# Second RMS norm of the prompt rows: one batched reciprocal-root round for blocks 1 to 3, on ScalarE and VectorE

A Trainium2 kernel in raw Bass, reviewed for correctness before it was run.

## The reference

~~~python
import math
import jax, jax.numpy as jnp
from jax import lax
import numpy as np
D_MODEL = 1024
BATCH = 1
SEQ = 512
DEPTH = 1
DEC_BATCH = 8
DEC_SEQ = 1
PAST_LEN = 4096
PAGE_SIZE = 128
MLA_HEADS = 8
MLA_NOPE = 64
MLA_ROPE = 32
MLA_V = 64
KV_RANK = 128
ROPE_THETA = 10000.0
FOX_HEADS = 8
FOX_DIM = 64
D_MIX = MLA_HEADS * MLA_V + FOX_HEADS * FOX_DIM
Q_BLOCK = 128
SPLITS = (MLA_HEADS * MLA_NOPE, MLA_HEADS * MLA_ROPE, KV_RANK, MLA_ROPE,
          FOX_HEADS * FOX_DIM, FOX_HEADS * FOX_DIM, FOX_HEADS * FOX_DIM, FOX_HEADS)
D_IN_PROJ = MLA_HEADS * (MLA_NOPE + MLA_ROPE) + KV_RANK + MLA_ROPE + 3 * FOX_HEADS * FOX_DIM + FOX_HEADS
PEER_HEADS = 8
PEER_KEYS = 128
PEER_EXPERTS = PEER_KEYS * PEER_KEYS
PEER_DKEY = 256
PEER_TOPK = 16
PEER_BLOCK = 128
NORM_EPS = 1e-6
NEG_INF = -1e30
kernel_name = 'hybrid_mla_fox_peer_step'
def rmsnorm(x, g):
    x32 = x.astype(jnp.float32)
    y = x32 * lax.rsqrt(jnp.mean(x32 * x32, axis=-1, keepdims=True) + NORM_EPS)
    return (y * g.astype(jnp.float32)).astype(x.dtype)
def rope(x, pos):
    half = MLA_ROPE // 2
    inv = jnp.power(ROPE_THETA, -jnp.arange(half, dtype=jnp.float32) / half)
    ang = pos.astype(jnp.float32)[:, None] * inv
    if x.ndim == 4:
        ang = ang[:, None, :]
    cos, sin = jnp.cos(ang), jnp.sin(ang)
    x32 = x.astype(jnp.float32)
    x1, x2 = x32[..., :half], x32[..., half:]
    return jnp.concatenate([x1 * cos - x2 * sin, x1 * sin + x2 * cos], axis=-1).astype(x.dtype)
def causal_block_attention(q_parts, k_parts, v, q_pos, k_pos, scale, c_q=None, c_k=None):
    B, T, H, _ = q_parts[0].shape
    qb = min(Q_BLOCK, T)
    nb = T // qb
    def blocks(a):
        return jnp.swapaxes(a.reshape((B, nb, qb) + a.shape[2:]), 0, 1)
    xs = (tuple(blocks(q) for q in q_parts), q_pos.reshape(nb, qb))
    if c_q is not None:
        xs = xs + (blocks(c_q),)
        ck = jnp.transpose(c_k, (0, 2, 1))[:, :, None, :]
    def one_block(args):
        qs, pos = args[0], args[1]
        s = None
        for qi, ki in zip(qs, k_parts):
            spec = 'bqhd,bsd->bhqs' if ki.ndim == 3 else 'bqhd,bshd->bhqs'
            term = jnp.einsum(spec, qi, ki, preferred_element_type=jnp.float32)
            s = term if s is None else s + term
        s = s * scale
        if c_q is not None:
            s = s + jnp.transpose(args[2].astype(jnp.float32), (0, 2, 1))[..., None] - ck
        mask = k_pos[None, :] <= pos[:, None]
        s = jnp.where(mask[None, None], s, NEG_INF)
        p = jax.nn.softmax(s, axis=-1)
        return jnp.einsum('bhqs,bshd->bqhd', p.astype(v.dtype), v)
    out = lax.map(one_block, xs)
    return jnp.swapaxes(out, 0, 1).reshape(B, T, H, v.shape[-1])
def token_mixers(xn, past, w_in, b_forget, g_q_nope, g_q_pe, g_ckv, g_k_pe, w_ukv, g_k_nope,
                 g_fox_q, g_fox_k, g_out_mla, g_out_fox, w_o):
    B, T, _ = xn.shape
    n_past = 0 if past is None else past[0].shape[1]
    pos = n_past + jnp.arange(T, dtype=jnp.int32)
    proj = jnp.einsum('btd,de->bte', xn, w_in)
    split_points = np.cumsum(SPLITS)[:-1].tolist()
    q_nope, q_pe, ckv, kpe, fq, fk, fv, f_logit = jnp.split(proj, split_points, axis=-1)
    q_nope = rmsnorm(q_nope.reshape(B, T, MLA_HEADS, MLA_NOPE), g_q_nope)
    q_pe = rope(rmsnorm(q_pe.reshape(B, T, MLA_HEADS, MLA_ROPE), g_q_pe), pos)
    ckv = rmsnorm(ckv, g_ckv)
    kpe = rope(rmsnorm(kpe, g_k_pe), pos)
    fq = rmsnorm(fq.reshape(B, T, FOX_HEADS, FOX_DIM), g_fox_q)
    fk = rmsnorm(fk.reshape(B, T, FOX_HEADS, FOX_DIM), g_fox_k)
    fv = fv.reshape(B, T, FOX_HEADS, FOX_DIM)
    logf = jax.nn.log_sigmoid((f_logit + b_forget).astype(jnp.float32))
    if past is None:
        ckv_all, kpe_all, fk_all, fv_all, logf_all = ckv, kpe, fk, fv, logf
    else:
        p_ckv, p_kpe, p_fk, p_fv, p_logf = past
        ckv_all = jnp.concatenate([p_ckv, ckv], axis=1)
        kpe_all = jnp.concatenate([p_kpe, kpe], axis=1)
        fk_all = jnp.concatenate([p_fk, fk], axis=1)
        fv_all = jnp.concatenate([p_fv, fv], axis=1)
        logf_all = jnp.concatenate([p_logf.astype(jnp.float32), logf], axis=1)
    S = n_past + T
    k_pos = jnp.arange(S, dtype=jnp.int32)
    kv = jnp.einsum('bsr,re->bse', ckv_all, w_ukv).reshape(B, S, MLA_HEADS, MLA_NOPE + MLA_V)
    k_nope = rmsnorm(kv[..., :MLA_NOPE], g_k_nope)
    v_mla = kv[..., MLA_NOPE:]
    o_mla = causal_block_attention((q_nope, q_pe), (k_nope, kpe_all), v_mla, pos, k_pos,
                                   (MLA_NOPE + MLA_ROPE) ** -0.5)
    c = jnp.cumsum(logf_all.astype(jnp.float32), axis=1)
    o_fox = causal_block_attention((fq,), (fk_all,), fv_all, pos, k_pos, FOX_DIM ** -0.5,
                                   c_q=c[:, n_past:], c_k=c)
    mixed = jnp.concatenate([rmsnorm(o_mla.reshape(B, T, MLA_HEADS * MLA_V), g_out_mla),
                             rmsnorm(o_fox.reshape(B, T, FOX_HEADS * FOX_DIM), g_out_fox)], axis=-1)
    out = jnp.einsum('bte,ed->btd', mixed, w_o)
    return out, (ckv, kpe, fk, fv, logf)
def peer_ffn(xn, w_peer_q, peer_sub_keys, peer_u, peer_v):
    B, T, D = xn.shape
    N = B * T
    n_blocks = -(-N // PEER_BLOCK)
    pad = n_blocks * PEER_BLOCK - N
    xf = jnp.pad(xn.reshape(N, D), ((0, pad), (0, 0))).reshape(n_blocks, PEER_BLOCK, D)
    def one_block(xb):
        q = jnp.einsum('td,de->te', xb, w_peer_q).reshape(PEER_BLOCK, PEER_HEADS, 2, PEER_DKEY // 2)
        s = jnp.einsum('thpc,hpkc->thpk', q, peer_sub_keys, preferred_element_type=jnp.float32)
        top_s, top_i = lax.top_k(s, PEER_TOPK)
        cand_s = (top_s[:, :, 0, :, None] + top_s[:, :, 1, None, :]).reshape(PEER_BLOCK, PEER_HEADS, PEER_TOPK * PEER_TOPK)
        cand_i = (top_i[:, :, 0, :, None] * PEER_KEYS + top_i[:, :, 1, None, :]).reshape(PEER_BLOCK, PEER_HEADS, PEER_TOPK * PEER_TOPK)
        best_s, best_pos = lax.top_k(cand_s, PEER_TOPK)
        expert = jnp.take_along_axis(cand_i, best_pos, axis=-1)
        gate = jax.nn.softmax(best_s, axis=-1)
        u = peer_u[expert]
        act = jax.nn.gelu(jnp.einsum('thkd,td->thk', u, xb, preferred_element_type=jnp.float32), approximate=False)
        return jnp.einsum('thk,thkd->td', (gate * act).astype(peer_v.dtype), peer_v[expert])
    y = lax.map(one_block, xf).reshape(n_blocks * PEER_BLOCK, D)[:N]
    return y.reshape(B, T, D).astype(xn.dtype)
def decoder_layer(x, past, g_attn, w_in, b_forget, g_q_nope, g_q_pe, g_ckv, g_k_pe, w_ukv, g_k_nope,
                  g_fox_q, g_fox_k, g_out_mla, g_out_fox, w_o, g_ffn, w_peer_q, peer_sub_keys, peer_u, peer_v):
    mix, rows = token_mixers(rmsnorm(x, g_attn), past, w_in, b_forget, g_q_nope, g_q_pe, g_ckv, g_k_pe,
                             w_ukv, g_k_nope, g_fox_q, g_fox_k, g_out_mla, g_out_fox, w_o)
    h = x + mix
    y = h + peer_ffn(rmsnorm(h, g_ffn), w_peer_q, peer_sub_keys, peer_u, peer_v)
    return y, rows
def setup_inputs(seed: int = 0) -> dict:
    key = jax.random.key(seed)
    k = jax.random.split(key, 32)
    f32 = jnp.float32
    def nrm(i, shape, scale):
        return scale * jax.random.normal(k[i], shape, f32)
    def gain(i, shape):
        return 1.0 + 0.1 * jax.random.normal(k[i], shape, f32)
    n_pages = PAST_LEN // PAGE_SIZE
    n_used = DEC_BATCH * n_pages
    n_pool = n_used + n_used // 4
    page_table = jax.random.permutation(k[7], n_pool)[:n_used].reshape(DEC_BATCH, n_pages).astype(jnp.int32)
    pool = (DEPTH, n_pool, PAGE_SIZE)
    return {
        'x_prompt': nrm(0, (BATCH, SEQ, D_MODEL), 1.0),
        'x_sample': nrm(1, (DEC_BATCH, DEC_SEQ, D_MODEL), 1.0),
        'cache_mla_latent': nrm(2, pool + (KV_RANK,), 1.0),
        'cache_mla_kpe': nrm(3, pool + (MLA_ROPE,), 1.0),
        'cache_fox_k': nrm(4, pool + (FOX_HEADS, FOX_DIM), 1.0),
        'cache_fox_v': nrm(5, pool + (FOX_HEADS, FOX_DIM), 1.0),
        'cache_fox_logf': jax.nn.log_sigmoid(3.0 + jax.random.normal(k[6], pool + (FOX_HEADS,), f32)),
        'page_table': page_table,
        'g_attn': gain(8, (DEPTH, D_MODEL)),
        'w_in': nrm(9, (DEPTH, D_MODEL, D_IN_PROJ), D_MODEL ** -0.5),
        'b_forget': jnp.linspace(1.0, 6.0, FOX_HEADS, dtype=f32)[None, :] + nrm(10, (DEPTH, FOX_HEADS), 0.1),
        'g_q_nope': gain(11, (DEPTH, MLA_NOPE)),
        'g_q_pe': gain(12, (DEPTH, MLA_ROPE)),
        'g_ckv': gain(13, (DEPTH, KV_RANK)),
        'g_k_pe': gain(14, (DEPTH, MLA_ROPE)),
        'w_ukv': nrm(15, (DEPTH, KV_RANK, MLA_HEADS * (MLA_NOPE + MLA_V)), KV_RANK ** -0.5),
        'g_k_nope': gain(16, (DEPTH, MLA_NOPE)),
        'g_fox_q': gain(17, (DEPTH, FOX_DIM)),
        'g_fox_k': gain(18, (DEPTH, FOX_DIM)),
        'g_out_mla': gain(19, (DEPTH, MLA_HEADS * MLA_V)),
        'g_out_fox': gain(20, (DEPTH, FOX_HEADS * FOX_DIM)),
        'w_o': nrm(21, (DEPTH, D_MIX, D_MODEL), D_MIX ** -0.5),
        'g_ffn': gain(22, (DEPTH, D_MODEL)),
        'w_peer_q': nrm(23, (DEPTH, D_MODEL, PEER_HEADS * PEER_DKEY), D_MODEL ** -0.5),
        'peer_sub_keys': nrm(24, (DEPTH, PEER_HEADS, 2, PEER_KEYS, PEER_DKEY // 2), (PEER_DKEY // 2) ** -0.5),
        'peer_u': nrm(25, (DEPTH, PEER_EXPERTS, D_MODEL), D_MODEL ** -0.5),
        'peer_v': nrm(26, (DEPTH, PEER_EXPERTS, D_MODEL), PEER_HEADS ** -0.5),
    }
def reference(x_prompt, x_sample, cache_mla_latent, cache_mla_kpe, cache_fox_k, cache_fox_v, cache_fox_logf,
              page_table, g_attn, w_in, b_forget, g_q_nope, g_q_pe, g_ckv, g_k_pe, w_ukv, g_k_nope,
              g_fox_q, g_fox_k, g_out_mla, g_out_fox, w_o, g_ffn, w_peer_q, peer_sub_keys, peer_u, peer_v):
    def gather(cache):
        g = cache[page_table]
        return g.reshape((g.shape[0], g.shape[1] * g.shape[2]) + g.shape[3:])
    y_prompt, y_sample = x_prompt, x_sample
    prompt_rows, sample_rows = [], []
    for l in range(DEPTH):
        lw = (g_attn[l], w_in[l], b_forget[l], g_q_nope[l], g_q_pe[l], g_ckv[l], g_k_pe[l], w_ukv[l],
              g_k_nope[l], g_fox_q[l], g_fox_k[l], g_out_mla[l], g_out_fox[l], w_o[l], g_ffn[l],
              w_peer_q[l], peer_sub_keys[l], peer_u[l], peer_v[l])
        y_prompt, rows_p = decoder_layer(y_prompt, None, *lw)
        past = (gather(cache_mla_latent[l]), gather(cache_mla_kpe[l]), gather(cache_fox_k[l]),
                gather(cache_fox_v[l]), gather(cache_fox_logf[l]))
        y_sample, rows_s = decoder_layer(y_sample, past, *lw)
        prompt_rows.append(rows_p)
        sample_rows.append(rows_s)
    lat_p, kpe_p, fk_p, fv_p, lf_p = [jnp.stack([r[i] for r in prompt_rows]) for i in range(5)]
    lat_s, kpe_s, fk_s, fv_s, lf_s = [jnp.stack([r[i] for r in sample_rows]) for i in range(5)]
    return (y_prompt, y_sample, lat_p, kpe_p, fk_p, fv_p, lf_p, lat_s, kpe_s, fk_s, fv_s, lf_s)
_drawn_inputs = setup_inputs
def setup_inputs(seed=0):
    import zlib
    import numpy as np
    out = dict(_drawn_inputs(seed))
    spreads = {}
    factors = {}
    for name, (base, spread) in spreads.items():
        noise = np.random.default_rng([zlib.crc32(name.encode()), seed]).standard_normal(out[name].shape)
        drawn = base * np.exp(spread * noise) if base else spread * noise
        out[name] = __import__('jax').numpy.asarray(drawn.astype(out[name].dtype))
    for name, factor in factors.items():
        out[name] = (out[name] * factor).astype(out[name].dtype)
    return out
~~~

## The kernel before

This version passed the check below.

Parts that the change does not touch are left out, as marked.

~~~python
from contextlib import ExitStack
import numpy as np
import concourse.bass as bass
from concourse import mybir
ALU = mybir.AluOpType
ACT = mybir.ActivationFunctionType
AX = mybir.AxisListType
F32 = mybir.dt.float32
U32 = mybir.dt.uint32
I32 = mybir.dt.int32
P = 128
D = 1024
DC = D // P
T = 512
NB = T // P
BD = 8
PAST = 4096
PAGE = 128
NPG = PAST // PAGE
H = 8
NOPE = 64
RP = 32
VD = 64
R = 128
FD = 64
KM = NOPE + RP
KF = FD + 2
QW = H * (KM + KF)
WIN = 2472
PHEADS = 8
NHP = 2 * PHEADS
TOPK = 16
SLOTS = PHEADS * TOPK
EPS = 1e-6
S_MLA = float(KM) ** -0.5
S_FOX = float(FD) ** -0.5
NEG = -1e30
RING = 8
KU = 4
NU = 2 * NPG
NCH = 8
CW = PAST // NCH
K_V0, K_U1, K_V1, K_U2 = range(0, 12), range(12, 36), range(36, 52), range(52, 64)
V_U2, V_V2, V_U3 = range(0, 8), range(8, 18), range(18, NPG)
TAIL_QPE, TAIL_CKV, TAIL_KPE, TAIL_F = 0, 256, 384, 416
TAIL = 424
G_QN, G_QPE, G_CKV, G_KPE, G_KN, G_FQ, G_FK, G_BF = 0, 64, 96, 224, 256, 320, 384, 448
GS = 456
C_ID, C_MASK, C_TRI, C_ONES, C_COS, C_SIN, C_DIM, C_IOTA, C_END = 0, 128, 256, 384, 512, 592, 672, 706, 722
E_HM, E_BT, E_B, E_VE, E_PAR, E_MOD, E_END = 0, 256, 384, 392, 1416, 1418, 1420
def build(nc, x_prompt, x_sample, w_in, w_k, w_v, w_kT, w_o, w_q, sub_keys, gains, g_cols, g_ffn, consts, dec_consts,
# ... lines 52 to 54 left out
    with ctx:
        def sb(name, shape, dt=F32):
            return ctx.enter_context(nc.sbuf_tensor(name, shape, dt))
        def sem(name):
            return ctx.enter_context(nc.semaphore(name))
        h_dram = nc.dram_tensor("h_scratch", (NB * P + BD, D), F32, kind="Internal").ap()
        qs_dram = nc.dram_tensor("q_scratch", (BD, QW), F32, kind="Internal").ap()
        ks_dram = nc.dram_tensor("k_scratch", (BD, QW), F32, kind="Internal").ap()
        vs_dram = nc.dram_tensor("v_scratch", (BD, H * FD), F32, kind="Internal").ap()
        cs_dram = nc.dram_tensor("c_scratch", (BD, R), F32, kind="Internal").ap()
        KB = 256
# ... lines 66 to 70 left out
        KT = part(77.5, 16 * T).rearrange("p (h t) -> p h t", h=16)
        V = part(109.5, NB * D).rearrange("p (b n) -> p b n", b=NB)
        QT = part(125.5, 16 * P).rearrange("p (h t) -> p h t", h=16)
        Qk = part(133.5, QW)
        Kk = part(133.5 + 5.0625, QW)
        mixT = part(144, NB * D).rearrange("p (b c t) -> p b c t", b=NB, c=DC)
        xn2 = part(144, NB * D).rearrange("p (b n) -> p b n", b=NB)
        sq = part(160, 2048)
        Pm = part(160, 1024).rearrange("p (i n) -> p i n", i=2)
        PT = part(164, 1024).rearrange("p (i n) -> p i n", i=2)
# ... lines 81 to 96 left out
        SA = part(0, PAST)
        CB = part(16, 2 * 3 * CW).rearrange("p (i k n) -> p i k n", i=2, k=3)
# ... lines 99 to 109 left out
        KS = part(0, QW)[0:BD, :]
        QK = part(5.25, 16 * KM)[0:BD, :]
        QN = part(11.5, 1024)[0:BD, :]
        QS = part(16, QW)[0:BD, :]
# ... lines 114 to 116 left out
        WO_S = [16, 20, 24, 32, 36, 40, 44, 48]
        wo_s = [part(k, D) for k in WO_S]
        WQ_S = [160, 168, 176, 0, 8, 52, 60, 144]
# ... lines 120 to 133 left out
        LG = part(168, PAST)
# ... lines 135 to 138 left out
        SCB = [6, 7, 0, 1]
        QKB = [7, 0, 1, 2, 3, 4, 5, 6]
        OPB = [0, 0, 2, 4]
        hs = part(72, D)
        hb = sb("hb", [P, D])
        gf = sb("gf", [P, D])
        con = sb("con", [P, C_END])
        gs = sb("gs", [P, GS])
        gT = sb("gT", [P, 2 * DC])
        ssa = sb("ssa", [P, 4])
        ssh = sb("ssh", [P, NB])
        ssv = sb("ssv", [P, 34])
        lnv = sb("lnv", [P, 34])
        r0v = sb("r0v", [P, 34])
        rv = sb("rv", [P, 34])
        tv = sb("tv", [P, 34])
        ckvn = sb("ckvn", [P, R])
# ... lines 156 to 172 left out
        ps = ctx.enter_context(nc.psum_tensor("ps", [P, 8, 512], F32))
        ident = con[:, C_ID:C_ID + P]
        h_of = [hb[:, :], hb[:, :], part(176, D), part(180, D)]
        const_in = sem("const_in")
        const2_in = sem("const2_in")
# ... lines 178 to 294 left out
        ROWS = [P] * NB + [BD]
        SBLK = NB
        PROJ_ORDER = [3, 2, 4, 0, 1]
        ORDER = [SBLK] + list(range(NB))
# ... lines 299 to 304 left out
        def _(sp):
# ... lines 306 to 312 left out
            sp.dma_start(wv, w_v).then_inc(const2_in, 16)
            sp.dma_start(gf[:, :], g_ffn.partition_broadcast(P)).then_inc(const2_in, 16)
            sp.dma_start(ptab[:, :], pages).then_inc(const2_in, 16)
            for t, b in enumerate(ORDER):
# ... lines 317 to 351 left out
            for b in range(2, NB):
                sp.dma_start(h_of[b], x_prompt[b * P:(b + 1) * P, :]).then_inc(x_late_in[b - 2], 16)
            for b in range(NB):
                if b == 1:
# ... lines 356 to 358 left out
                sp.wait_ge(h_made, b + 1)
                sp.dma_start(h_dram[b * P:(b + 1) * P, :], h_of[b]).then_inc(h_stored if b < 2 else h_late_stored, 16)
            sp.wait_ge(sc_done, 4 * NB)
            sp.dma_start(dcon, dec_consts).then_inc(dec_in, 16)
# ... lines 363 to 447 left out
        def _(act):
            steps = [0, 0, 0]
            LN_EXP = "natural_log_exp_and_others"
            act.preload_act_table_set(LN_EXP)
            def step(ins):
                steps[0] += 1
                ins.then_inc(a_step, 1)
                act.wait_ge(a_step, steps[0])
            def rms(n, k):
                steps[1] += 1
                act.wait_ge(rms_in, steps[1])
# ... lines 459 to 467 left out
            for t in range(2):
                x_squares(t)
                rms(ROWS[ORDER[t]], 1)
            for t, b in enumerate(ORDER):
                n = ROWS[b]
# ... lines 473 to 486 left out
                nc.scalar.activation(V[0:n, vb, 512:1024], ps[0:n, 3, :], ACT.Copy).then_inc(v_done, 1)
                rms(n, 34)
                act.wait_ge(fz_done, t + 1)
                step(nc.scalar.activation(fz[0:n, 2, :], fz[0:n, 1, :], ACT.Exp, scale=-1.0))
# ... lines 491 to 498 left out
                k3 = Kk[0:n, 0:H * KM].rearrange("p (h d) -> p h d", h=H)
                nc.scalar.activation(q3[:, :, NOPE:KM], rp9[0:n, 0:8, :], ACT.Copy)
                nc.scalar.activation(k3[:, :, NOPE:KM], rp9[0:n, 8:9, :].to_broadcast([n, H, RP]),
                                     ACT.Copy).then_inc(rp_copied, 1)
                rms(n, 8)
                if b == SBLK:
                    continue
                for gi in range(0, 8, 2):
                    act.wait_ge(qk_ps, 8 * b + gi + 1)
                    kd = KM if gi % 4 < 2 else KF
                    src = ps[0:kd, QKB[gi], :].rearrange("p (h t) -> p h t", h=4)
                    h0 = 4 * (gi % 4)
                    dst = QT[0:kd, h0:h0 + 4, :] if gi < 4 else KT[0:kd, h0:h0 + 4, b * P:(b + 1) * P]
                    nc.scalar.activation(dst, src, ACT.Copy).then_inc(qk_even, 1)
                w = (b + 1) * P
                def copy_pT(hh):
                    act.wait_ge(pT_ps, 16 * b + hh + 1)
                    if 16 * b + hh >= 2:
                        act.wait_ge(o_ps, 16 * b + hh - 1)
                    nc.scalar.activation(PT[:, hh % 2, 0:w], ps[:, 4 + hh % 2, 0:w],
                                         ACT.Copy).then_inc(pT_done[1], 1)
                for hh in range(16):
                    act.wait_ge(max_done, 16 * b + hh + 1)
                    if 16 * b + hh >= 2:
                        act.wait_ge(pT_ps, 16 * b + hh - 1)
                    nc.scalar.activation(Pm[:, hh % 2, 0:w], ps[:, 2 + hh % 2, 0:w], ACT.Exp,
                                         bias=nmx[:, hh:hh + 1], accum_out=rs[:, hh:hh + 1]
                                         ).then_inc(exp_done, 1)
                    if hh and (hh - 1) % 2:
                        copy_pT(hh - 1)
                    if t < NB and hh == 4:
                        x_squares(t + 1)
                    if t < NB and hh == 6:
                        rms(P, 1)
                copy_pT(15)
                act.wait_ge(mx_done, b + 1)
                act.wait_ge(o_ps, 16 * (b + 1))
                for i in range(2):
                    last = nc.scalar.activation(sq[:, i * 512:(i + 1) * 512], mx[:, i * 512:(i + 1) * 512],
                                                ACT.Square, accum_out=ssa[:, 1 + i:2 + i])
                last.then_inc(sumsq, 1)
                rms(P, 2)
            def gate_exp(b):
                n = ROWS[b]
                act.wait_ge(gexp_in, b + 1)
                nc.scalar.activation(gate[0:n, b % 2, :], gate[0:n, b % 2, :], ACT.Exp).then_inc(gexp_out, 1)
            def h_square(b):
                act.wait_ge(h_made, b + 1)
                nc.scalar.activation(xn2[:, b, :], h_of[b], ACT.Square, accum_out=ssh[:, b:b + 1]).then_inc(sumsq, 1)
            for b in range(NB):
                if b == 0:
                    h_square(0)
                    rms(P, 1)
                if b == 1:
                    for a in range(1, NB):
                        h_square(a)
                    for a in range(1, NB):
                        rms(P, 1)
                    gate_exp(0)
                act.wait_ge(tr_ps, b + 1)
                if b == 2:
                    act.wait_ge(h_stored, 16 * 2)
                for i in range(2):
                    last = nc.scalar.activation(xT2[b][:, i * 512:(i + 1) * 512], ps[:, 6 + i, :], ACT.Copy)
                last.then_inc(xnT2_done, 1)
                def copy_rows(i):
                    act.wait_ge(q_ps, 4 * b + i + 1)
                    nc.scalar.activation(qrows[:, 512 * i:512 * i + 512], ps[:, 2 + i, :], ACT.Copy).then_inc(qr_done, 1)
                def copy_queries(i):
                    if b:
                        act.wait_ge(qt_ps, 4 * (b - 1) + i + 1)
                        act.wait_ge(sc_ps, 4 * b - 3 + i)
                    else:
                        act.wait_ge(q_ps, i + 1)
                    nc.scalar.activation(qpT[:, 4 * i:4 * i + 4, :], ps[:, 2 + i, :]
                                         .rearrange("p (g t) -> p g t", g=4), ACT.Copy).then_inc(q_done, 1)
                def copy_scores(i):
                    act.wait_ge(sc_ps, 4 * b + i + 1)
                    if b == 2 and i == 0:
                        act.wait_ge(h_late_stored, 16 * 2)
                        act.wait_ge(xn2_done, NB)
                    if b == 3 and i == 0:
                        act.wait_ge(top_done, 1)
                    nc.scalar.activation(sc[:, b % 3, 4 * i:4 * i + 4, :], ps[:, SCB[i], :]
                                         .rearrange("p (g t) -> p g t", g=4), ACT.Copy).then_inc(sc_done, 1)
                if b:
                    copy_rows(0)
                    copy_rows(1)
                copy_queries(0)
                for i in range(1, 4):
                    if b and i < 3:
                        copy_rows(i + 1)
                    copy_queries(i)
                    copy_scores(i - 1)
                copy_scores(3)
            def gelu(b):
                act.preload_act_table_set("gelu_and_others")
                act.wait_ge(u_used, P * (b + 1))
                nc.scalar.activation(acc[:, :], acc[:, :], ACT.Gelu).then_inc(gelu_done, 1)
                act.preload_act_table_set(LN_EXP)
            def load_h(b):
                if b:
                    act.wait_ge(stored, 16 * b)
                else:
                    act.wait_ge(q_ps, 4 * NB)
                act.dma_start(hb[:, :], h_dram[b * P:(b + 1) * P, :]).then_inc(h_in, 16)
            def store_y(b):
                act.wait_ge(y_done, b + 1)
                act.dma_start(y_prompt[b * P:(b + 1) * P, :], hb[:, :]).then_inc(stored, 16)
            def score_units(units):
                for n in units:
                    s = n // 2
                    for q in range(4):
                        m = 4 * n + q
# ... lines 613 to 672 left out
            nc.scalar.activation(oX[0:BD, 0:512], mxs[0:BD, 512:1024], ACT.Square,
                                 accum_out=ssa[0:BD, 2:3]).then_inc(sumsq, 1)
            rms(BD, 2)
            act.wait_ge(s_h, 1)
            nc.scalar.activation(mxs[0:BD, :], hs[0:BD, :], ACT.Square, accum_out=ssa[0:BD, 3:4]).then_inc(sumsq, 1)
            rms(BD, 1)
            act.wait_ge(s_tr, 2)
            nc.scalar.activation(xTs, ps[:, 7, 0:64].rearrange("p (c t) -> p c t", c=DC), ACT.Copy).then_inc(s_xT, 1)
# ... lines 681 to 695 left out
        def _(dve):
            count = {"step": 0, "rms": 0, "ssq": 0, "sq": 0}
            V_ = nc.vector
            def after(ins):
# ... lines 700 to 702 left out
            def step(ins):
                dve.wait_ge(v_step, after(ins))
            def rms(n, k):
                count["rms"] += 1
                dve.wait_ge(rms_out, count["rms"])
                step(V_.tensor_tensor(tv[0:n, 0:k], r0v[0:n, 0:k], r0v[0:n, 0:k], ALU.mult))
                step(V_.tensor_tensor(tv[0:n, 0:k], tv[0:n, 0:k], ssv[0:n, 0:k], ALU.mult))
                step(V_.tensor_scalar(tv[0:n, 0:k], tv[0:n, 0:k], -0.5, 1.5, ALU.mult, ALU.add))
                step(V_.tensor_tensor(rv[0:n, 0:k], tv[0:n, 0:k], r0v[0:n, 0:k], ALU.mult))
            def rms_of(n, src, dim):
                count["ssq"] += 1
                dve.wait_ge(sumsq, count["ssq"])
                V_.tensor_scalar(ssv[0:n, 0:src.shape[1]], src, 1.0 / dim, EPS, ALU.mult, ALU.add).then_inc(rms_in, 1)
                rms(n, src.shape[1])
            def heads(ap, n, h=H):
                return ap.rearrange("p (h d) -> p h d", h=h)
# ... lines 719 to 732 left out
            def x_scale(t):
                m = ROWS[ORDER[t]]
                rms(m, 1)
                V_.tensor_scalar(hb[0:m, :], hb[0:m, :], rv[0:m, 0:1], None, ALU.mult).then_inc(x_norm, 1)
            def x_gain(t):
                m = ROWS[ORDER[t]]
# ... lines 739 to 749 left out
            for t, b in enumerate(ORDER):
# ... lines 751 to 764 left out
                V_.scalar_tensor_tensor(fz[0:n, 1, :], fz[0:n, 0, :], -1.0, fz[0:n, 0, :], ALU.mult,
                                        ALU.max).then_inc(fz_done, 1)
                rms(n, 34)
                if t:
                    dve.wait_ge(rows_out, 80 * t)
                if t == 1:
                    dve.wait_ge(s_rows, 64)
                V_.scalar_tensor_tensor(ckvn[0:n, :], ps[0:n, 4, TAIL_CKV:TAIL_KPE], rv[0:n, 32:33],
                                        gs[0:n, G_CKV:G_CKV + R], ALU.mult, ALU.mult).then_inc(ckv_done, 1)
                V_.tensor_scalar(rv[0:n, 0:8], rv[0:n, 0:8], S_MLA, None, ALU.mult)
                V_.tensor_scalar(rv[0:n, 8:16], rv[0:n, 8:16], S_FOX, None, ALU.mult)
                step(V_.tensor_scalar(rv[0:n, 24:32], rv[0:n, 24:32], S_MLA, None, ALU.mult))
                q3 = heads(Qk[0:n, 0:H * KM], n)
                k3 = heads(Kk[0:n, 0:H * KM], n)
                V_.tensor_tensor(pe9[0:n, 0:8, :], heads(ps[0:n, 4, 0:256], n), bc(rv[0:n, 24:32], n, H, RP), ALU.mult)
                V_.tensor_scalar(pe9[0:n, 8, :], ps[0:n, 4, TAIL_KPE:TAIL_F], rv[0:n, 33:34], None, ALU.mult)
                V_.tensor_tensor(q3[:, :, 0:NOPE], heads(ps[0:n, 0, :], n), bc(rv[0:n, 0:8], n, H, NOPE), ALU.mult)
                V_.tensor_tensor(q3f[0:n, :, 0:FD], heads(ps[0:n, 1, :], n), bc(rv[0:n, 8:16], n, H, FD), ALU.mult)
                step(V_.tensor_tensor(k3f[0:n, :, 0:FD], heads(ps[0:n, 2, :], n), bc(rv[0:n, 16:24], n, H, FD), ALU.mult))
                V_.tensor_tensor(pe9[0:n, 0:8, :], pe9[0:n, 0:8, :], gb(G_QPE, n, H, RP), ALU.mult)
                V_.tensor_tensor(pe9[0:n, 8, :], pe9[0:n, 8, :], gs[0:n, G_KPE:G_KPE + RP], ALU.mult)
# ... lines 786 to 803 left out
                V_.tensor_scalar(ssv[0:n, 0:8], ssv[0:n, 0:8], 1.0 / NOPE, EPS, ALU.mult, ALU.add).then_inc(rms_in, 1)
                rms(n, 8)
                step(V_.tensor_tensor(k3[:, :, 0:NOPE], heads(ps[0:n, 5, :], n), bc(rv[0:n, 0:8], n, H, NOPE), ALU.mult))
                step(V_.tensor_tensor(k3[:, :, 0:NOPE], k3[:, :, 0:NOPE], gb(G_KN, n, H, NOPE), ALU.mult))
                if b == SBLK:
# ... lines 809 to 815 left out
                dve.wait_ge(rp_copied, t + 1)
                V_.tensor_scalar(k3f[:, :, FD:FD + 1], cc, -1.0, None, ALU.mult).then_inc(qk_done, 1)
                for gi in range(1, 8, 2):
                    dve.wait_ge(qk_ps, 8 * b + gi + 1)
                    kd = KM if gi % 4 < 2 else KF
                    src = ps[0:kd, QKB[gi], :].rearrange("p (h t) -> p h t", h=4)
                    h0 = 4 * (gi % 4)
                    dst = QT[0:kd, h0:h0 + 4, :] if gi < 4 else KT[0:kd, h0:h0 + 4, b * P:(b + 1) * P]
                    V_.tensor_copy(dst, src).then_inc(qk_odd, 1)
                w = (b + 1) * P
                def copy_pT(hh):
                    dve.wait_ge(pT_ps, 16 * b + hh + 1)
                    if 16 * b + hh >= 2:
                        dve.wait_ge(o_ps, 16 * b + hh - 1)
                    V_.tensor_copy(PT[:, hh % 2, 0:w], ps[:, 4 + hh % 2, 0:w]).then_inc(pT_done[0], 1)
                for hh in range(16):
                    dve.wait_ge(s_ps, 16 * b + hh + 1)
                    step(V_.tensor_tensor(ps[:, 2 + hh % 2, b * P:w], ps[:, 2 + hh % 2, b * P:w],
                                          con[:, C_MASK:C_MASK + P], ALU.add))
                    V_.tensor_reduce(nmx[:, hh:hh + 1], ps[:, 2 + hh % 2, 0:w], AX.X, ALU.max,
                                     negate=True).then_inc(max_done, 1)
                    if hh and (hh - 1) % 2 == 0:
                        copy_pT(hh - 1)
                    if t < NB and hh == 5:
                        x_mean(t + 1)
                    if t < NB and hh == 7:
                        x_scale(t + 1)
                    if t < NB and hh == 12:
                        x_gain(t + 1)
                dve.wait_ge(o_ps, 16 * (b + 1))
                step(V_.reciprocal(rs[:, :], rs[:, :]))
                V_.tensor_tensor(heads(mx[:, 0:512], P), heads(ps[:, 0, :], P), bc(rs[:, 0:8], P, H, VD), ALU.mult)
                V_.tensor_tensor(heads(mx[:, 512:1024], P), heads(ps[:, 1, :], P), bc(rs[:, 8:16], P, H, VD),
                                 ALU.mult).then_inc(mx_done, 1)
                rms_of(P, ssa[:, 1:3], 512)
                V_.tensor_scalar(mx[:, 0:512], mx[:, 0:512], rv[:, 0:1], None, ALU.mult)
                V_.tensor_scalar(mx[:, 512:1024], mx[:, 512:1024], rv[:, 1:2], None, ALU.mult).then_inc(m_norm, 1)
                dve.wait_ge(m_tr, b + 1)
                for i in range(2):
                    last = V_.tensor_tensor(mixT[:, b, 4 * i:4 * i + 4, :],
                                            ps[:, 6 + i, :].rearrange("p (c t) -> p c t", c=4),
                                            gT[:, DC + 4 * i:DC + 4 * i + 4].unsqueeze(2).to_broadcast([P, 4, P]),
                                            ALU.mult)
                last.then_inc(mixT_done, 1)
            dve.wait_ge(const2_in, 16 * 4)
            def add_x(b):
                dve.wait_ge(op_ps, b + 1)
                if b < 2:
                    dve.wait_ge(x_in, 16 * (NB + 1 + b + 1))
                else:
                    dve.wait_ge(x_late_in[b - 2], 16)
                for i in range(2):
                    last = V_.tensor_tensor(h_of[b][:, i * 512:(i + 1) * 512], ps[:, OPB[b] + i, :],
                                            h_of[b][:, i * 512:(i + 1) * 512], ALU.add)
                last.then_inc(h_made, 1)
            def norm2(b):
                rms_of(P, ssh[:, b:b + 1], D)
                V_.scalar_tensor_tensor(xn2[:, b, :], h_of[b], rv[:, 0:1], gf[:, :], ALU.mult,
                                        ALU.mult).then_inc(xn2_done, 1)
            def top16_of_two(two):
                c = [after(V_.max(v[:, 0:8], src)) for v, _, src, _ in two]
                for i, (v, pos, src, rest) in enumerate(two):
                    dve.wait_ge(v_step, c[i])
                    c[i] = after(V_.max_index(pos[:, 0:8], v[:, 0:8], src))
                for i, (v, pos, src, rest) in enumerate(two):
                    dve.wait_ge(v_step, c[i])
                    c[i] = after(V_.match_replace(rest, v[:, 0:8], src, NEG))
                for i, (v, pos, src, rest) in enumerate(two):
                    dve.wait_ge(v_step, c[i])
                    c[i] = after(V_.max(v[:, 8:16], rest))
                for i, (v, pos, src, rest) in enumerate(two):
                    dve.wait_ge(v_step, c[i])
                    c[i] = after(V_.max_index(pos[:, 8:16], v[:, 8:16], rest))
                dve.wait_ge(v_step, c[1])
            def top_subkeys(b, scores, lo, hi):
                n = ROWS[b]
                for hp in range(lo, hi, 2):
                    top16_of_two([(topv[0:n, hp + i, :], topi[0:n, hp + i, :], scores(hp + i),
                                   mrep[0:n, i * P:(i + 1) * P]) for i in range(2)])
            def top_experts(b):
                n = ROWS[b]
                big = sc[0:n, b % 3, :, :].rearrange("p g k -> p (g k)")
                b4 = big.rearrange("p (h a c) -> p h a c", h=PHEADS, a=TOPK)
                b3 = big.rearrange("p (x a) -> p x a", a=TOPK)
                v4 = topv[0:n].rearrange("p (h i) k -> p h i k", i=2)
                f4 = topf[0:n].rearrange("p (h i) k -> p h i k", i=2)
                at = topi[0:n].rearrange("p a b -> p (a b)")
                pos, hi = at[:, 0:SLOTS], at[:, SLOTS:2 * SLOTS]
                fpos = mrep[0:n, :].rearrange("p (i x) -> p i x", i=2)
                iota = con[0:n, C_IOTA:C_IOTA + TOPK].unsqueeze(1).to_broadcast([n, SLOTS, TOPK])
                all4 = [n, PHEADS, TOPK, TOPK]
                if b:
                    dve.wait_ge(idx_ps, b)
                V_.tensor_copy(topf[0:n], topi[0:n])
                step(V_.tensor_tensor(b4, v4[:, :, 0, :].unsqueeze(3).to_broadcast(all4),
                                      v4[:, :, 1, :].unsqueeze(2).to_broadcast(all4), ALU.add))
                for h in range(0, PHEADS, 2):
                    top16_of_two([(gate[0:n, b % 2, TOPK * k:TOPK * (k + 1)], pos[:, TOPK * k:TOPK * (k + 1)],
                                   big[:, 256 * k:256 * (k + 1)], big[:, 256 * k:256 * (k + 1)])
                                  for k in (h, h + 1)])
                step(V_.tensor_scalar(hi, pos, 4, None, ALU.logical_shift_right))
                V_.tensor_copy(fpos[:, 0, :], hi)
                step(V_.tensor_scalar(pos, pos, 15, None, ALU.bitwise_and))
                step(V_.tensor_copy(fpos[:, 1, :], pos))
                for i, dst in enumerate((eidf[0:n, :], fpos[:, 0, :])):
                    step(V_.tensor_tensor(b3, fpos[:, i, :].unsqueeze(2).to_broadcast([n, SLOTS, TOPK]), iota,
                                          ALU.is_equal))
                    step(V_.tensor_tensor(b4, b4, f4[:, :, i, :].unsqueeze(2).to_broadcast(all4), ALU.mult))
                    step(V_.tensor_reduce(dst, b3, AX.X, ALU.add))
                step(V_.scalar_tensor_tensor(eidf[0:n, :], eidf[0:n, :], float(P), fpos[:, 0, :], ALU.mult, ALU.add))
                V_.tensor_copy(eidx[0:n, :], eidf[0:n, :]).then_inc(top_done, 1)
                g3 = gate[0:n, b % 2, :].rearrange("p (h k) -> p h k", h=PHEADS)
                step(V_.tensor_copy(fz[0:n, 0, :].unsqueeze(2), g3[:, :, 0:1]))
                V_.tensor_tensor(g3, g3, bc(fz[0:n, 0, :], n, PHEADS, TOPK), ALU.subtract).then_inc(gexp_in, 1)
# ... lines 930 to 993 left out
            def u_phase(b, between):
                for k in range(SLOTS):
                    if k % 8 == 0 and k // 8 in between:
                        for f in between[k // 8]:
                            f()
                    q = 2 * P * b + k
                    dve.wait_ge(g[q % RING], 16 * (q // RING + 1))
                    V_.tensor_tensor_reduce(ring[:, q % RING, :], ring[:, q % RING, :], xn2[:, b, :], 1.0, 0.0,
                                            ALU.mult, ALU.add, acc[:, k:k + 1]).then_inc(u_used, 1)
                dve.wait_ge(gates_done, b + 1)
                dve.wait_ge(gelu_done, b + 1)
                V_.tensor_tensor(acc[:, :], acc[:, :], gate[:, b % 2, :], ALU.mult).then_inc(w_done, 1)
                dve.wait_ge(w_ps, b + 1)
                if b:
                    dve.wait_ge(v_used, P * b)
                V_.tensor_copy(Wd, ps[:, 7, 0:P].rearrange("p (j c) -> p j c", j=4)).then_inc(W_done, 1)
            def add_y(b):
                dve.wait_ge(v_used, P * (b + 1))
                dve.wait_ge(h_in, 16 * (b + 1))
                for i in range(2):
                    last = V_.tensor_tensor(hb[:, i * 512:(i + 1) * 512], ps[:, i, :],
                                            hb[:, i * 512:(i + 1) * 512], ALU.add)
                last.then_inc(y_done, 1)
            def zero_W():
                dve.wait_ge(sc_ps, 4 * NB)
                step(V_.memset(W32[:, :, :, :].rearrange("p j c m -> p (j c m)"), 0.0))
            def combine_chunk(c):
                dve.wait_ge(chunk_r0, c + 1)
                A, B, R2, r0 = CB[:, c % 2, 0, :], CB[:, c % 2, 1, :], CB[:, c % 2, 2, :], r0d[:, c % 2, :]
                step(V_.tensor_scalar(R2, R2, 1.0 / NOPE, EPS, ALU.mult, ALU.add))
                step(V_.tensor_tensor(R2, R2, r0, ALU.mult))
                step(V_.tensor_tensor(R2, R2, r0, ALU.mult))
                step(V_.tensor_scalar(R2, R2, -0.5, 1.5, ALU.mult, ALU.add))
                step(V_.tensor_tensor(R2, R2, r0, ALU.mult))
                step(V_.tensor_tensor(B, B, R2, ALU.mult))
                V_.tensor_tensor(SA[:, c * CW:(c + 1) * CW], A, B, ALU.add).then_inc(chunk_done, 1)
            def soften_1():
                dve.wait_ge(chunk_done, NCH)
                dve.wait_ge(lg_gathered, 16 * NPG)
                step(V_.tensor_tensor_scan(LG, con[:, C_ONES:C_ONES + 1].to_broadcast([P, PAST]), LG, 0.0,
                                           ALU.mult, ALU.add))
                step(V_.tensor_tensor(dsm[:, 37:38], LG[:, PAST - 1:PAST], dsm[:, 33:34], ALU.add))
                step(V_.scalar_tensor_tensor(SA, LG, dsm[:, 37:38], SA, ALU.subtract, ALU.subtract))
                step(V_.tensor_reduce(dsm[:, 38:39], SA, AX.X, ALU.min))
                V_.scalar_tensor_tensor(dsm[:, 34:35], dsm[:, 32:33], -1.0, dsm[:, 38:39], ALU.mult,
                                        ALU.min).then_inc(soft_max, 1)
            def soften_2():
                dve.wait_ge(soft_exp, 1)
                V_.tensor_scalar(dsm[:, 48:56], dcon[:, E_B:E_B + BD], dsm[:, 35:36], None,
                                 ALU.mult).then_inc(dq_done, 1)
                step(V_.tensor_tensor(dsm[:, 39:40], dsm[:, 36:37], dsm[:, 35:36], ALU.add))
                step(V_.reciprocal(dsm[:, 40:41], dsm[:, 39:40]))
                V_.tensor_tensor(dsm[:, 41:42], dsm[:, 40:41], dcon[:, E_PAR:E_PAR + 1], ALU.mult)
                step(V_.tensor_tensor(dsm[:, 42:43], dsm[:, 40:41], dcon[:, E_PAR + 1:E_PAR + 2], ALU.mult))
                dve.wait_ge(pd_ps, 1)
                V_.tensor_copy(pself, ps[0:BD, 2, 256:384]).then_inc(dq_done, 1)
            add_x(0)
            norm2(0)
            for i in range(4):
                dve.wait_ge(sc_done, i + 1)
                top_subkeys(0, scores_of(0), 4 * i, 4 * i + 4)
            top_experts(0)
            for b in range(1, NB):
                add_x(b)
            copy_idxT(0)
            norm2(1)
            u_phase(0, {1: [lambda: norm2(2)], 2: [lambda: norm2(3)], 15: [lambda: finish_gates(0), zero_W]})
            decode_queries_1()
            decode_queries_2()
            top_subkeys(1, scores_of(1), 0, 16)
            top_experts(1)
            combine_chunk(0)
            u_phase(1, {1: [lambda: add_y(0)], 2: [lambda: copy_idxT(1), lambda: combine_chunk(1)],
                        5: [lambda: combine_chunk(2)], 6: [lambda: finish_gates(1)], 8: [lambda: combine_chunk(3)]})
            top_subkeys(2, scores_of(2), 0, 16)
            top_experts(2)
            step(V_.tensor_copy(lgf, prow))
            step(V_.tensor_scalar(lgf, lgf, 16.0, dcon[:, E_MOD:E_MOD + 1], ALU.mult, ALU.add))
            V_.tensor_copy(lgi, lgf).then_inc(lg_in, 1)
            combine_chunk(4)
            combine_chunk(5)
            u_phase(2, {1: [lambda: add_y(1)], 2: [lambda: copy_idxT(2)], 3: [lambda: combine_chunk(6)],
                        4: [lambda: finish_gates(2)], 6: [lambda: combine_chunk(7)], 8: [soften_1], 9: [soften_2]})
            top_subkeys(3, scores_of(3), 0, 16)
            top_experts(3)
            u_phase(3, {1: [lambda: add_y(2)], 2: [lambda: copy_idxT(3)], 4: [lambda: finish_gates(3)]})
            dve.wait_ge(k_used, 4 * NPG)
            step(V_.scalar_tensor_tensor(oX, ps[:, 4, :], dsm[:, 41:42], dcon[:, E_VE:E_VE + 512], ALU.mult, ALU.mult))
            step(V_.scalar_tensor_tensor(oY, ps[:, 5, :], dsm[:, 42:43], dcon[:, E_VE + 512:E_VE + 1024],
                                         ALU.mult, ALU.mult))
            V_.tensor_tensor(oX, oX, oY, ALU.add)
            step(V_.tensor_scalar(oL, ps[:, 6, 0:P], dsm[:, 41:42], None, ALU.mult))
            V_.scalar_tensor_tensor(oL, ps[:, 6, P:2 * P], dsm[:, 42:43], oL, ALU.mult, ALU.add).then_inc(oL_done, 1)
            dve.wait_ge(d_ps, 3)
            V_.tensor_copy(mxs[0:BD, 0:512], ps[0:BD, 3, :])
            V_.tensor_copy(mxs[0:BD, 512:1024], ps[0:BD, 2, :]).then_inc(dm_done, 1)
            rms_of(BD, ssa[0:BD, 1:3], 512)
            V_.tensor_scalar(mxs[0:BD, 0:512], mxs[0:BD, 0:512], rv[0:BD, 0:1], None, ALU.mult)
            V_.tensor_scalar(mxs[0:BD, 512:1024], mxs[0:BD, 512:1024], rv[0:BD, 1:2], None,
                             ALU.mult).then_inc(s_xn, 1)
            dve.wait_ge(s_tr, 1)
            V_.tensor_tensor(xTs, ps[:, 7, 0:64].rearrange("p (c t) -> p c t", c=DC),
                             gT[:, DC:2 * DC].unsqueeze(2).to_broadcast([P, DC, BD]), ALU.mult).then_inc(s_mT, 1)
            dve.wait_ge(s_op, 1)
            dve.wait_ge(sx_in, 16)
            for i in range(2):
                last = V_.tensor_tensor(hs[0:BD, i * 512:(i + 1) * 512], ps[0:BD, 2 + i, :],
                                        hs[0:BD, i * 512:(i + 1) * 512], ALU.add)
            last.then_inc(s_h, 1)
            rms_of(BD, ssa[0:BD, 3:4], D)
            V_.scalar_tensor_tensor(xs2, hs[0:BD, :], rv[0:BD, 0:1], gf[0:BD, :], ALU.mult, ALU.mult).then_inc(s_xn, 1)
            V_.tensor_copy(selT, ident[0:BD, 0:BD].unsqueeze(2).to_broadcast([BD, BD, P])).then_inc(selT_done, 1)
            dve.wait_ge(s_sc, 1)
            top_subkeys(SBLK, lambda hp: ps[0:BD, 2 + hp // 4, P * (hp % 4):P * (hp % 4) + P], 0, 16)
            top_experts(SBLK)
            finish_gates(SBLK)
            copy_idxT(SBLK)
            V_.tensor_copy(dsm[:, 56:64], ps[:, 7, 8:16]).then_inc(s_gT, 1)
            add_y(3)
            for k in range(BD):
                q = 2 * P * NB + k
                dve.wait_ge(g[q % RING], 16 * (q // RING + 1))
# ... lines 1116 to 1130 left out
        def _(pe):
            T_ = nc.tensor
# ... lines 1133 to 1239 left out
            def route(b):
                pe.wait_ge(xn2_done, b + 1)
                if b:
                    pe.wait_ge(h_made, NB)
                    pe.wait_ge(sc_done, 4 * b)
                    pe.wait_ge(idxT_done, 1)
                transposes(xn2[:, b, :], (6, 7), P, tr_ps)
                pe.wait_ge(xnT2_done, b + 1)
                if b == 0:
# ... lines 1249 to 1547 left out
_OUTS = [
# ... lines 1549 to 1551 left out
_FLAT = [(T, D), (BD, D), (T, R), (T, RP), (T, H * FD), (T, H * FD), (T, H),
         (BD, R), (BD, RP), (BD, H * FD), (BD, H * FD), (BD, H)]
_NAMES = ["y_prompt", "y_sample", "lat_p", "kpe_p", "fk_p", "fv_p", "lf_p", "lat_s", "kpe_s", "fk_s", "fv_s", "lf_s"]
# ... lines 1555 to 1618 left out
def kernel(**inputs):
# ... lines 1620 to 1623 left out
    args = {k: nc.dram_tensor(k, a.shape, mybir.dt.from_np(a.dtype), kind="ExternalInput").ap()
            for k, a in arrays.items()}
    for name, shape in zip(_NAMES, _FLAT):
        args[name] = nc.dram_tensor(name, shape, F32, kind="ExternalOutput").ap()
# ... lines 1628 to 1631 left out
~~~

## The change

The second RMS norm of prompt blocks 1, 2 and 3 used three separate round trips between VectorE and ScalarE, each for one column of `ssh`. The change computes the three reciprocal roots in one round over `ssh[:, 1:NB]` and leaves them in `rv[:, 0:3]`. `norm2(b)` then only scales its block by the matching column, so the two calls inside `u_phase(0)` no longer wait for ScalarE. Block 0 keeps its own round, because its routing starts first.

~~~diff
--- before.py
+++ after.py
@@ -551,10 +551,9 @@
                     rms(P, 1)
                 if b == 1:
                     for a in range(1, NB):
                         h_square(a)
-                    for a in range(1, NB):
-                        rms(P, 1)
+                    rms(P, NB - 1)
                     gate_exp(0)
                 act.wait_ge(tr_ps, b + 1)
                 if b == 2:
                     act.wait_ge(h_stored, 16 * 2)
@@ -868,10 +867,10 @@
                     last = V_.tensor_tensor(h_of[b][:, i * 512:(i + 1) * 512], ps[:, OPB[b] + i, :],
                                             h_of[b][:, i * 512:(i + 1) * 512], ALU.add)
                 last.then_inc(h_made, 1)
             def norm2(b):
-                rms_of(P, ssh[:, b:b + 1], D)
-                V_.scalar_tensor_tensor(xn2[:, b, :], h_of[b], rv[:, 0:1], gf[:, :], ALU.mult,
+                r = max(b - 1, 0)
+                V_.scalar_tensor_tensor(xn2[:, b, :], h_of[b], rv[:, r:r + 1], gf[:, :], ALU.mult,
                                         ALU.mult).then_inc(xn2_done, 1)
             def top16_of_two(two):
                 c = [after(V_.max(v[:, 0:8], src)) for v, _, src, _ in two]
                 for i, (v, pos, src, rest) in enumerate(two):
@@ -1047,16 +1046,18 @@
                 step(V_.tensor_tensor(dsm[:, 42:43], dsm[:, 40:41], dcon[:, E_PAR + 1:E_PAR + 2], ALU.mult))
                 dve.wait_ge(pd_ps, 1)
                 V_.tensor_copy(pself, ps[0:BD, 2, 256:384]).then_inc(dq_done, 1)
             add_x(0)
+            rms_of(P, ssh[:, 0:1], D)
             norm2(0)
             for i in range(4):
                 dve.wait_ge(sc_done, i + 1)
                 top_subkeys(0, scores_of(0), 4 * i, 4 * i + 4)
             top_experts(0)
             for b in range(1, NB):
                 add_x(b)
             copy_idxT(0)
+            rms_of(P, ssh[:, 1:NB], D)
             norm2(1)
             u_phase(0, {1: [lambda: norm2(2)], 2: [lambda: norm2(3)], 15: [lambda: finish_gates(0), zero_W]})
             decode_queries_1()
             decode_queries_2()
~~~

## The check

The check is the build for the chip, then a run in the instruction-level simulator with its race detector on. The run must end, and the outputs must be finite and agree with the reference within bounds. The ways it can end:

A. it passes
B. a data race: two accesses to the same memory (SBUF, PSUM or DRAM) that nothing orders, a PSUM bank conflict among them
C. a semaphore race: a wait that different increments can meet, or an increment or clear that is not ordered with a wait and can change what the wait sees
D. deadlock or hang: instructions wait on each other for ever, whether the build finds the cycle, the simulator stops, or the run times out
E. NaN or inf turns up in an output or on the way
F. wrong values: finite, but they differ from the reference by more than the check allows
G. a read of memory that was never written or still holds another tile's data, or an access out of bounds
H. the build refuses the kernel: no space, an operand or instruction that the hardware rules do not allow, or a check of the builder such as low-precision accumulation
I. the chip stops the program with an error

## The review, before the run

**sumsq, and the reads of `ssh`.** This place deserves the least trust. ScalarE's `h_square(b)` writes `ssh[:, b:b + 1]` through `accum_out` and signals with `.then_inc(sumsq, 1)`. Blocks 1, 2 and 3 therefore still give three increments. On VectorE, `rms_of` does `count["ssq"] += 1` and `dve.wait_ge(sumsq, count["ssq"])`, so each call accounts for exactly one increment.

Counts up to this point:
- Mixers, beside the five increments of `x_squares`, which `x_mean` counts and which are left out of these numbers: four increments (one per prompt block) and four `rms_of` calls.
- Block 0: on that count, increment 5, call 5.
- Blocks 1 to 3: on that count, increments 6, 7 and 8, which used to meet calls 6, 7 and 8.
- After the change, one call `rms_of(P, ssh[:, 1:NB], D)` waits for 6 on that count and then reads all three columns.

On that count: Value 6 means that only `h_square(1)` has completed. Columns 2 and 3 of `ssh` are written under increments 7 and 8 of that count, for which nothing waits.

**Could another semaphore close the gap?** After `h_square(3)`, ScalarE goes to `rms(P, NB - 1)`, which waits for the very `rms_in` that the doubtful `tensor_scalar` raises. It sends VectorE no other signal in between. `add_x` raises `h_made`, which runs from VectorE to ScalarE, the wrong direction. `copy_idxT(0)` depends on TensorE's index transposes. TensorE's `route(1)` needs `xn2_done` 2, which comes later. So no path orders the read after the two writes.

**Timing.** `h_square(3)` can start only when `add_x(3)` has raised `h_made` to 4. By the Trainium skill's page "ScalarE: Activation LUTs", an ACTIVATE with immediate operands over 1024 elements costs about 186 + 853 ns, roughly 1 µs. VectorE has only `copy_idxT(0)` left before it reads `ssh[:, 3:4]`. The overlap is likely in practice; the column may even be unwritten and hold NaN.

**Later calls.** The deficit of two stays. The decode call `rms_of(BD, ssa[0:BD, 1:3], 512)` waits for 7 and the next for 8 on the same count, both already reached. VectorE then reads `ssa[0:BD, 1:3]` while ScalarE is still squaring `mxs`. The old contents are the sums of prompt block 3, so an early read gives a wrong decode norm. This is a second unordered pair on the same semaphore.

**rms_in / rms_out.** ScalarE drops from three `rms` calls to one, and VectorE from three `rms_of` calls to one. The counts match, with width 3 on both sides, so there is no deadlock. The low `sumsq` waits cannot hang either.

**`rv` kept across calls.** `norm2(2)` and `norm2(3)` run at k = 8 and 16 of `u_phase(0)`. Between the batched round and those calls nothing shown runs `rms`, so `rv[:, 0:3]` survives. `r = max(b - 1, 0)` gives 0, 0, 1, 2, which is right for block 0 and for the batch.

**`xn2` as scratch.** `h_square` writes squares into `xn2[:, b, :]` and `norm2` overwrites them. `norm2` runs after `rms_out`, which ScalarE raises behind all three squares in its in-order queue. Safe.

**`h_of` reuse.** `copy_scores` still waits for `xn2_done` to reach `NB` before block 2's scores, and the four `xn2_done` increments remain. Safe.

**Shapes and numerics.** `ssv`, `lnv`, `r0v`, `rv` and `tv` have 34 columns, and three are used. The `1.0 / dim` and `EPS` arithmetic is the same per column. Safe.

**Semaphore form.** All `sumsq` increments come from ScalarE in program order, so the wait is unambiguous; it is merely too low.

The race detector should report VectorE's read of `ssh[:, 2:4]` against ScalarE's `accum_out` writes. The main alternative is that NaN from an unwritten column is reported first.

A 2%, B 86%, C 2%, D 1%, E 5%, F 2%, G 2%, H 0%, I 0%

Forecast: B

## The result

The version read memory that it had not written, or went out of bounds.

~~~text
RuntimeError: Attempt to read data for sbuf tensor ssh (id: 13) accessed memory that's partially uninitialized
~~~

## The repair

A later version passed the same check. Against the failing version:

~~~diff
--- before.py
+++ after.py
@@ -702,20 +702,20 @@
             def step(ins):
                 dve.wait_ge(v_step, after(ins))
             def rms(n, k):
                 count["rms"] += 1
                 dve.wait_ge(rms_out, count["rms"])
                 step(V_.tensor_tensor(tv[0:n, 0:k], r0v[0:n, 0:k], r0v[0:n, 0:k], ALU.mult))
                 step(V_.tensor_tensor(tv[0:n, 0:k], tv[0:n, 0:k], ssv[0:n, 0:k], ALU.mult))
                 step(V_.tensor_scalar(tv[0:n, 0:k], tv[0:n, 0:k], -0.5, 1.5, ALU.mult, ALU.add))
                 step(V_.tensor_tensor(rv[0:n, 0:k], tv[0:n, 0:k], r0v[0:n, 0:k], ALU.mult))
-            def rms_of(n, src, dim):
-                count["ssq"] += 1
+            def rms_of(n, src, dim, squares=1):
+                count["ssq"] += squares
                 dve.wait_ge(sumsq, count["ssq"])
                 V_.tensor_scalar(ssv[0:n, 0:src.shape[1]], src, 1.0 / dim, EPS, ALU.mult, ALU.add).then_inc(rms_in, 1)
                 rms(n, src.shape[1])
             def heads(ap, n, h=H):
                 return ap.rearrange("p (h d) -> p h d", h=h)
             def bc(ap, n, h, d):
                 return ap.unsqueeze(2).to_broadcast([n, h, d])
             def gb(a, n, h, d):
                 return gs[0:n, a:a + d].unsqueeze(1).to_broadcast([n, h, d])
@@ -1050,19 +1050,19 @@
             rms_of(P, ssh[:, 0:1], D)
             norm2(0)
             for i in range(4):
                 dve.wait_ge(sc_done, i + 1)
                 top_subkeys(0, scores_of(0), 4 * i, 4 * i + 4)
             top_experts(0)
             for b in range(1, NB):
                 add_x(b)
             copy_idxT(0)
-            rms_of(P, ssh[:, 1:NB], D)
+            rms_of(P, ssh[:, 1:NB], D, NB - 1)
             norm2(1)
             u_phase(0, {1: [lambda: norm2(2)], 2: [lambda: norm2(3)], 15: [lambda: finish_gates(0), zero_W]})
             decode_queries_1()
             decode_queries_2()
             top_subkeys(1, scores_of(1), 0, 16)
             top_experts(1)
             combine_chunk(0)
             u_phase(1, {1: [lambda: add_y(0)], 2: [lambda: copy_idxT(1), lambda: combine_chunk(1)],
                         5: [lambda: combine_chunk(2)], 6: [lambda: finish_gates(1)], 8: [lambda: combine_chunk(3)]})
~~~

## Which parts matter

Each of these was run through the same check:

- only the part of the repair at lines 711 to 712 (from `def rms_of(n, src, dim):`) of the failing version: read memory that it had not written, or went out of bounds, as before

## Why

`rms_of` keeps its own count of squares: `count["ssq"] += 1`, then `dve.wait_ge(sumsq, count["ssq"])`. Each call thus adds exactly one increment to that count.

On ScalarE, `h_square(b)` writes `accum_out=ssh[:, b:b + 1]` and adds one to `sumsq`. Blocks 1, 2 and 3 give three increments. Before the change, three calls of `rms_of` met them one by one, and each call read only the column that its own increment covers.

The change merges the three calls into `rms_of(P, ssh[:, 1:NB], D)`. The count still rises by one. If S is the value reached for block 0, the call waits for S + 1, which says that `ssh[:, 1:2]` is written. The next instruction, `V_.tensor_scalar(ssv[0:n, 0:src.shape[1]], src, ...)`, reads columns 1, 2 and 3. Columns 2 and 3 belong to S + 2 and S + 3. The deficit of two does not depend on S.

Nothing shown later closes the gap. `h_square(2)` starts only after `add_x(2)` has raised `h_made` to 3, and `h_square(3)` after it reaches 4. Those signals go from VectorE to ScalarE. After the three `add_x` calls VectorE has only `copy_idxT(0)` before the read, while ScalarE must still run its squares in order.

In the code shown, `h_square` is the only writer of `ssh`, so each column is written once. A read that comes early therefore finds memory that was never written. Column 1 was written and at least one of columns 2 and 3 was not, which gives the tool's "partially uninitialized" for `ssh`.

The repair has two parts:
- The new parameter `squares=1` with `count["ssq"] += squares` lets one call account for several increments.
- The argument `NB - 1` in `rms_of(P, ssh[:, 1:NB], D, NB - 1)` makes this call wait for S + 3.

ScalarE raises `sumsq` for the three squares in code order, so S + 3 means that all three columns are written. This cures the missing order and does not merely quiet the check.

The run of the first part alone failed as before: with the default of 1 and the call unchanged, it computes the same wait. The second part alone was not run; without the parameter, Python would refuse the fourth argument. Both are needed.

The repair also puts the later waits right. With the deficit of two, the decode calls on `ssa` would wait for values already reached, and the first of them could read the sums of an earlier block. The failing run shows nothing of this, and it was not run separately.

The rest of the change stays in the passing version: one `rms(P, NB - 1)` on ScalarE, and `norm2` taking column `r = max(b - 1, 0)` of `rv`. Neither has to do with the fault.

The evidence does not settle whether one or both columns were unwritten at the read. Nor does it show whether the race detector would have reported the same pair had the read come later.

## On a chip

Yes, it could do harm. By the Trainium skill's page "Trainium Architecture — The Big Picture", engines run in parallel and synchronize only through semaphores, so an early VectorE read would take whatever bytes lie in the columns of `ssh[:, 2:4]` not yet written and could scale their blocks by wrong roots; nothing in the code shown would report it. This rests on that page and the code; no chip run is shown, and a slow enough VectorE could hide it.

## The review in hindsight

The review named the cause exactly: the deciding step was to count three `sumsq` increments against one `count["ssq"] += 1`, and to see that "Value 6 means that only `h_square(1)` has completed." It then chose B, and gave G 2%.

The step that went wrong is the last one: "The race detector should report VectorE's read of `ssh[:, 2:4]` against ScalarE's `accum_out` writes." It rated it far likelier that the unordered pair would be reported than that the unwritten contents of the memory would be.

The review already held what it needed to choose otherwise. It wrote that "the column may even be unwritten and hold NaN", that `h_square(3)` cannot start before `add_x(3)`, and that VectorE has little left to do before the read. What it did not ask is whether `ssh` has any earlier writer. In the code shown only `h_square` writes it, once per column, so an early read is a read of unwritten memory. Its alternative, NaN from the column, put most of that chance on E instead of G.

The point about the decode calls, which would wait for values already reached, follows from the same arithmetic.

## What to carry to other kernels

When several waits on one semaphore are merged into a single call, check that the wait now counts every producer's increment, not one per call; a running counter inside a helper hides this and shifts all later waits too. A parameter that allows the larger count cures nothing until the call passes it, as the run of that part alone showed. When the late write is the first write of those bytes, a read that runs before it can surface as a read of unwritten memory rather than as a race, as it did here.
